# A change to a kernel

A Trainium2 kernel in raw Bass. Each change is traced through the code before it is run; then its result is given, and at the end why.

## The inputs

From the reference program:

~~~python
D_MODEL = 1024
BATCH = 1
SEQ = 256
DEPTH = 2
CHUNK = 64
Q_BLOCK = 128
SSD_HEADS = 16
SSD_HEAD_DIM = 64
SSD_INNER = SSD_HEADS * SSD_HEAD_DIM
SSD_GROUPS = 2
SSD_STATE = 128
SSD_CONV = 4
SSD_CONV_DIM = SSD_INNER + 2 * SSD_GROUPS * SSD_STATE
SB_HEADS = 8
SB_HEAD_DIM = 64
SB_WIDTH = SB_HEADS * SB_HEAD_DIM
MLA_HEADS = 8
MLA_Q_RANK = 256
MLA_KV_RANK = 128
MLA_NOPE = 64
MLA_ROPE = 32
MLA_V = 64
ROPE_THETA = 10000.0
FOX_HEADS = 8
FOX_HEAD_DIM = 64
FOX_WIDTH = FOX_HEADS * FOX_HEAD_DIM
EVEN_IN = SSD_INNER + SSD_CONV_DIM + SSD_HEADS + 3 * SB_WIDTH
EVEN_OUT = SSD_INNER + SB_WIDTH
ODD_IN = MLA_Q_RANK + MLA_KV_RANK + MLA_ROPE + 3 * FOX_WIDTH + FOX_HEADS
ODD_OUT = MLA_HEADS * MLA_V + FOX_WIDTH
MOE_GROUPS = 4
MOE_EXPERTS_PER_GROUP = 4
MOE_EXPERTS = MOE_GROUPS * MOE_EXPERTS_PER_GROUP
MOE_TOP_K = 2
MOE_FF = 256
DEEPNORM_ALPHA = (2.0 * DEPTH) ** 0.25
DEEPNORM_BETA = (8.0 * DEPTH) ** -0.25
LN_EPS = 1e-5
RMS_EPS = 1e-6
N_EVEN = (DEPTH + 1) // 2
def setup_inputs(seed=0):
    out = dict(first_inputs(seed))
    for name, value in second_inputs(seed + 1).items():
        if name != "x":
            out[name + "_2"] = value
    return out
def setup_inputs(seed=0):
    import zlib
    import numpy as np
    out = dict(_drawn_inputs(seed))
    spreads = {}
    factors = {'ev_d_skip': 6.202,
     'ev_norm_g': 2.96,
     'od_q_norm_g': 8.0,
     'od_kv_norm_g': 8.0,
     'moe_b_group': 8.0,
     'moe_b_expert': 4.306,
     'l1_da_q_norm_2': 3.183,
     'l1_da_k_norm_2': 3.714,
     'l1_da_lambda_q1_2': 2.964,
     'l1_da_lambda_q2_2': 3.185,
     'l1_da_subln_2': 3.279,
     'l1_moe_norm_2': 3.969}
    for name, (base, spread) in spreads.items():
        noise = np.random.default_rng([zlib.crc32(name.encode()), seed]).standard_normal(out[name].shape)
        drawn = base * np.exp(spread * noise) if base else spread * noise
        out[name] = __import__('jax').numpy.asarray(drawn.astype(out[name].dtype))
    for name, factor in factors.items():
        out[name] = (out[name] * factor).astype(out[name].dtype)
    return out
~~~

## The kernel

This version passes the check below. Parts that the changes do not touch are left out, as marked.

~~~python
import math
import numpy as np
import concourse.bass as bass
from concourse import mybir
F32 = mybir.dt.float32
F32R = mybir.dt.float32r
I32 = mybir.dt.int32
U32 = mybir.dt.uint32
ALU = mybir.AluOpType
ACT = mybir.ActivationFunctionType
AX = mybir.AxisListType.X
P = 128
D = 1024
S = 256
T = S // P
DC = D // P
SSD_H, SSD_P, SSD_G, SSD_N = 16, 64, 2, 128
SSD_INNER = SSD_H * SSD_P
CONV_K = 4
CONV_DIM = SSD_INNER + 2 * SSD_G * SSD_N
# ... lines 21 to 23 left out
SB_W = SB_H * HD
# ... lines 25 to 43 left out
PW = 4096
# ... lines 45 to 51 left out
def piece_plan():
# ... lines 53 to 61 left out
    q0 = o + CONV_DIM + SSD_H
    even = [("q", "feat", columns("ev_w_in", q0, q0 + 512), 512), ("k", "feat", columns("ev_w_in", q0 + 512, q0 + 1024), 512),
            ("v", "tok", columns("ev_w_in", q0 + 1024, q0 + 1536), 512),
# ... lines 65 to 133 left out
def build(nc, w, out):
    sems = {}
    def sem(name):
        if name not in sems:
            sems[name] = nc.alloc_semaphore(name)
        return sems[name]
# ... lines 140 to 166 left out
    UNITS = {"m0": MOE_GRP, "m1": MOE_GRP, "m2": MOE2_E}
    SLOTS_MOVED, SUMS_MOVED, moves = {}, {}, 5
    for t, n in UNITS.items():
        SLOTS_MOVED[t] = moves + 2 + (4 if t == "m2" else 2) + 1
        SUMS_MOVED[t] = moves = SLOTS_MOVED[t] + n
    CONST_ALL = 4
    CHOICES = {"m0": 1, "m1": 1, "m2": 2}
# ... lines 174 to 180 left out
    psum = [nc.alloc_psum_tensor(f"bank{i}", [P, 512], F32).ap() for i in range(8)]
    par, par_at = {}, 0
    par_all = sb("par_all", [P, sum(int(np.prod(shape)) for _, shape in PARAMETERS)])
    for k, (name, shape) in enumerate(PARAMETERS):
# ... lines 185 to 208 left out
    for k, (t, plan, outs) in enumerate((("ev", even_pieces, even_out), ("od", odd_pieces, odd_out),
# ... lines 210 to 212 left out
    for k, t in enumerate(("ev", "m0", "od", "m1", "sg", "ff", "da", "m2")):
# ... lines 214 to 216 left out
    ROUTER = {"m0": 0, "m1": 1, "m2": 2}
    NEXT = {"m0": "od", "m1": "sg", "ff": "da"}
    FROM_OUT, FROM_UNITS = ((6, 7), (4, 5)), ((3, 4), (5, 6))
    TURN_BANK = {"m0": FROM_OUT, "m1": FROM_OUT, "m2": FROM_OUT, "ff": FROM_OUT, "od": FROM_UNITS, "sg": FROM_UNITS,
                 "da": ((2, 7), (3, 4))}
    TILES = [slice(j * P, (j + 1) * P) for j in range(T)]
# ... lines 223 to 229 left out
    for t, plan, outs in (("ev", even_pieces, even_out), ("od", odd_pieces, odd_out), ("sg", sg_pieces, sg_out),
                          ("da", da_pieces, da_out)):
        for k, (_, _, n, _) in enumerate(plan):
            released[n] = ("pj_split", 4 * (FIRST_P[t] + k + 1))
        for k, n in enumerate(outs):
# ... lines 235 to 333 left out
    def rms_scale(src, junk, n):
        for j in range(T):
            vlink(V.tensor_tensor_reduce(out=junk, in0=src[:, j, :], in1=src[:, j, :], scale=1.0, scalar=0.0,
# ... lines 337 to 339 left out
    def keep_busy_tensor(bank, n):
        for _ in range(n):
            nc.tensor.matmul(psum[bank][:, 0:P], ident, upto, start=True, stop=True)
# ... lines 343 to 367 left out
    def x_lo_tile_vector(t, j):
        for b in range(2):
            V.wait_ge(sem("x_hi_ready"), 4 * MIXER[t] + 2 * j + b + 1)
            cs = slice(4 * b, 4 * b + 4)
            V.tensor_tensor(xm_lo[:, cs, TILES[j]], turned(t, j, b) if t == "od" else xT[:, cs, TILES[j]],
                            xm_hi[:, cs, TILES[j]].bitcast(F32), ALU.subtract).then_inc(sem("x_split"), 1)
    def x_hi_tiles_scalar(act, t):
        for j in range(T):
            for b in range(2):
                cs = slice(4 * b, 4 * b + 4)
# ... lines 378 to 390 left out
    PLANS = {"ev": even_pieces, "od": odd_pieces, "sg": sg_pieces, "da": da_pieces}
    def x_lo_vector(t, b):
        V.wait_ge(sem("x_hi_ready"), DC // 2 * MIXER[t] + b + 1)
        cs = slice(2 * b, 2 * b + 2)
        V.tensor_tensor(xm_lo[:, cs, :], xT[:, cs, :], xm_hi[:, cs, :].bitcast(F32), ALU.subtract)\
            .then_inc(sem("x_split"), 1)
    def piece_hi_scalar(act, t, n, ks=range(4)):
        if n == len(PLANS[t]):
            return
        _, _, g, cols = PLANS[t][n]
        piece_wait(act, g)
        for k in ks:
# ... lines 403 to 406 left out
            nc.scalar.copy(pj_hi[:, 2 * k:2 * k + 2, 0:cols], piece_ap(g)[:, 2 * k:2 * k + 2, :]).then_inc(sem("pj_hi_ready"), 1)
    def piece_lo_vector(dve, t, n, ks):
        if n == len(PLANS[t]):
            return
        _, _, g, cols = PLANS[t][n]
        for k in ks:
            dve.wait_ge(sem("pj_hi_ready"), 4 * (FIRST_P[t] + n) + k + 1)
            cs = slice(2 * k, 2 * k + 2)
            V.tensor_tensor(pj_lo[:, cs, 0:cols], piece_ap(g)[:, cs, :], pj_hi[:, cs, 0:cols].bitcast(F32),
                            ALU.subtract).then_inc(sem("pj_split"), 1)
    def project_first_tensor(pe, t, first_bank):
        _, _, _, cols = PLANS[t][0]
        turn_tile_tensor(pe, t, 0)
        for j in range(T):
            for k in range(4):
# ... lines 422 to 427 left out
                for c in (2 * k, 2 * k + 1):
                    last = three_products(psum[first_bank + j][:, 0:cols], (xm_hi[:, c, TILES[j]], xm_lo[:, c, TILES[j]]),
                                          (pj_hi[:, c, 0:cols], pj_lo[:, c, 0:cols]), c == 0, c == DC - 1)
# ... lines 431 to 446 left out
    def project_quarter(pe, t, n, k, first_bank):
        _, kind, g, cols = PLANS[t][n]
# ... lines 449 to 451 left out
        for c in (2 * k, 2 * k + 1):
            for half in range(1 if kind == "few" else 2):
                bank = psum[first_bank + half]
                if kind == "few":
                    last = three_products(bank[0:cols, 0:S], (pj_hi[:, c, 0:cols], pj_lo[:, c, 0:cols]),
                                          (xm_hi[:, c, :], xm_lo[:, c, :]), c == 0, c == DC - 1)
                elif kind == "tok":
                    rows_ = slice(half * P, (half + 1) * P)
                    last = three_products(bank[:, 0:cols], (xm_hi[:, c, rows_], xm_lo[:, c, rows_]),
                                          (pj_hi[:, c, 0:cols], pj_lo[:, c, 0:cols]), c == 0, c == DC - 1)
                else:
                    for m in range(2):
                        ws = slice((2 * half + m) * P, (2 * half + m + 1) * P)
# ... lines 465 to 470 left out
    def out_tensor(pe, t, mix, mixT, plan):
# ... lines 472 to 485 left out
        for k, n in enumerate(plan):
# ... lines 487 to 500 left out
        for half in range(2):
# ... lines 502 to 508 left out
        for half in range(2):
# ... lines 510 to 513 left out
    def mixed_features_vector(t, mixT, n_pieces, gain=None):
        for g in range(2 * n_pieces):
            V.wait_ge(sem("mixt_turned"), 2 * FIRST_O[t] + g + 1)
            k, c0 = g // 2, 2 * (g % 2)
            src = psum[4 + g % 2].rearrange("p (c t) -> p c t", c=2)
            dst = mixT[:, k, c0:c0 + 2, :]
            if gain is not None and k < gain.shape[1]:
                ins = V.tensor_tensor(dst, src, over(gain[:, k, c0:c0 + 2], 2, S), ALU.mult)
            else:
                ins = V.tensor_copy(dst, src)
            ins.then_inc(sem("mixt_read"), 1)
    TRI = [(0, 0), (1, 0), (1, 1)]
    def attention_tensor(pe, t, units, logits, probs, probsT, value, dv):
        U0 = FIRST_U[t]
        for u in range(units + 2):
# ... lines 529 to 532 left out
            if 1 <= u <= units:
                v = u - 1
                if v == 0:
                    keep_busy_tensor(6, 5)
# ... lines 537 to 542 left out
            if u >= 2:
# ... lines 544 to 547 left out
                for i, (j, s) in enumerate(TRI):
# ... lines 549 to 551 left out
    def attention_scalar(act, t, units, masked, nbias, probs, sums, probsT):
        U0 = FIRST_U[t]
        for u in range(units + 1):
            if u < units:
# ... lines 556 to 558 left out
                for j, (a, b) in enumerate(((0, 1), (1, 3))):
                    ins = nc.scalar.activation(probs[:, u % 2, a:b, :], masked[:, u % 2, a:b, :], ACT.Exp,
# ... lines 561 to 569 left out
    def attention_vector(t, units, look, masked, nbias, sums, write):
        U0 = FIRST_U[t]
        for u in range(units + 2):
            if u < units:
# ... lines 574 to 577 left out
                for j, (a, b) in enumerate(((0, 1), (1, 3))):
# ... lines 579 to 622 left out
    def routed_gpsimd(pool, t):
        g, r, q0, n = nc.gpsimd, ROUTER[t], FFS[t][2], UNITS[t]
# ... lines 625 to 628 left out
        def gather(u):
            pool.wait_ge(sem("rows_turned"), 2 * (q0 + u))
            g.indirect_dma_start(out=row_x, out_offset=None, in_=token_rows, in_offset=slot_rows(u))\
                .then_inc(sem("rows_fetched"), 16)
        def add_sums(u):
            pool.wait_ge(sem("sums_copied"), q0 - r + u + 1)
# ... lines 635 to 639 left out
        if t == "m2":
            pool.wait_ge(sem("normed"), T)
        g.dma_start(by_tile(token_rows), normed if t == "m2" else h).then_inc(sem("scratch_moved"), 16)
        if t != "m2":
            pool.wait_ge(sem("h_scaled"), r + 1)
        g.dma_start(by_tile(token_sums), h if t == "m2" else scaled).then_inc(sem("scratch_moved"), 16)
# ... lines 646 to 661 left out
    def phases_gpsimd(pool):
# ... lines 663 to 667 left out
        work = {1: "m0", 3: "m1", 5: "ff", 7: "m2"}
# ... lines 669 to 711 left out
    SB_AT = {4 * n + k: i for i, (n, k) in enumerate(((2, 1), (2, 2), (2, 3), (3, 1), (3, 3), (4, 0), (4, 1), (4, 2), (4, 3),
# ... lines 713 to 720 left out
    def sb_slot_tensor(pe, i):
# ... lines 722 to 739 left out
        if i >= 3:
# ... lines 741 to 747 left out
            for b, (j, s) in enumerate(TRI):
# ... lines 749 to 861 left out
    def even_tensor(pe):
# ... lines 863 to 897 left out
        for i, (j, half) in enumerate(((1, 0), (1, 1), (0, 0), (0, 1))):
# ... lines 899 to 924 left out
    def even_evacuate_scalar(act, n):
        A, name = nc.scalar, even_pieces[n][0]
        for half in range(1 if name == "dt" else 2):
            full_wait(act, "ev", half, n)
            bank = psum[2 * (n % 2) + half]
            pair, cs = bank.rearrange("p (c t) -> p c t", c=2), slice(2 * half, 2 * half + 2)
            if name == "q":
                A.mul(sbq_even[0:64, cs, :], pair[0:64], HD ** -0.5)
                ins = A.mul(sbq_odd[64:P, cs, :], pair[64:P], HD ** -0.5)
            elif name == "k":
                ins = A.copy(sbk[:, cs, :], pair)
# ... lines 936 to 939 left out
            elif name == "xbc":
                if n == 6 and half == 0:
                    act.wait_ge(sem("ev_conv_sum"), 4)
                ins = A.copy(xp[:, n % 2, cs, CONV_K - 1:], pair)
# ... lines 944 to 964 left out
    def ssd_scalar(act, g, r):
        base = 4 * g
        def fade(s, bank):
# ... lines 968 to 970 left out
            nc.scalar.activation(decay[:, s], psum[bank].rearrange("p (i l) -> p i l", i=4), ACT.Exp).then_inc(sem("ev_decay"), 1)
# ... lines 972 to 982 left out
    def even_scalar(act):
        A = nc.scalar
        for k in range(4):
            cs = slice(2 * k, 2 * k + 2)
# ... lines 987 to 991 left out
        for n in range(EV_N):
            for k in range(4):
# ... lines 994 to 1004 left out
                if at == 19:
                    A.preload_act_table_set("natural_log_exp_and_others")
                    act.wait_ge(sem("ev_dt"), 1)
                    A.activation(dt_e, dt_e, ACT.Exp).then_inc(sem("ev_dt_terms"), 1)
                    act.wait_ge(sem("ev_dt_terms"), 1)
                    A.activation(dt_e, dt_e, ACT.Ln, bias=1.0).then_inc(sem("ev_dt_terms"), 1)
                    A.activation(a_neg, par["a_log"], ACT.Exp).then_inc(sem("ev_dt_terms"), 1)
                if at == 22:
                    act.wait_ge(sem("ev_cum"), 1)
                    A.activation(carry.rearrange("p a j h -> p (a j h)"), psum[4][:, 0:64], ACT.Exp)\
# ... lines 1015 to 1048 left out
    def ssd_vector(dve, g, r):
        base, heads = 4 * g, slice(8 * g, 8 * g + 8)
        cols, mixed = slice(512 * g, 512 * g + 512), slice(SB_W + 512 * g, SB_W + 512 * g + 512)
# ... lines 1052 to 1059 left out
        if r == 0:
            for j in range(T):
                dve.wait_ge(sem("ev_tok_turned"), 2 * g + j + 1)
                src = by_head(psum[4 + j])
                vlink(V.tensor_tensor(by_head(xdt[:, j, cols]), src, over(dt[:, j, heads], 2, SSD_P), ALU.mult))
                if j == 0:
                    dve.wait_ge(sem("ev_dt_terms"), 4)
                    vlink(V.tensor_tensor(by_head(xdd[:, cols]), by_head(xdt[:, 0, cols]),
                                          over(carry[:, 1, 0, heads], 2, SSD_P), ALU.mult), sem("ev_xdd"))
                vlink(V.tensor_tensor(by_head(ev_mix[:, j, mixed]), src, over(par["d_skip"][:, heads], 2, SSD_P), ALU.mult),
# ... lines 1070 to 1075 left out
        if r == 3:
# ... lines 1077 to 1080 left out
            off = xdd[:, cols]
# ... lines 1082 to 1084 left out
        if r == 4:
            y, off = ev_mix[:, 1, mixed], xdd[:, cols]
# ... lines 1087 to 1169 left out
    tok_hi, tok_lo = parts("tok_hi", T, D), parts("tok_lo", T, D)
# ... lines 1171 to 1175 left out
    pick_t = parts("pick_t", T, P)
    pick_r = parts("pick_r", T, P)
    normed = arena[:, carved[0]:carved[0] + T * D].rearrange("p (j d) -> p j d", j=T)
# ... lines 1179 to 1181 left out
    xg = [(parts_at(f"xg{i}_hi", at, DC, P), parts_at(f"xg{i}_lo", at + 4 * DC * P, DC, P)) for i, at in enumerate((xt_at, tok_at))]
# ... lines 1183 to 1196 left out
    FFS = {"m0": (0, 0, 0, MOE_GRP, 4), "m1": (16, 16, 4, MOE_GRP, 4), "ff": (32, 32, 8, 1, DENSE_FF // BLK),
           "m2": (43, 54, 8, MOE2_E, MOE2_FF // BLK)}
    FF_PHASE = {"m0": 0, "m1": 1, "ff": 2, "m2": 3}
# ... lines 1200 to 1231 left out
        last = make_step(t, u, loops, 1)
# ... lines 1233 to 1238 left out
                unit(side, side, False)
        else:
            with eng.Fori(0, n // 2 - 1) as v:
                for side in range(2):
                    unit(2 * v + side, side, False)
        for side in range(2):
            unit(n - 2 + side, side, side == 1)
    def gate_up_tensor(pe, st, x, pair):
        if pair == 0:
            pe.wait_ge(sem("hid_done"), st["s"] - 1 + CREDIT)
        for k in (2 * pair, 2 * pair + 1):
            pe.wait_ge(sem("gu_split"), GU_PIECES * st["G"] + k + 1 + GU_CREDIT)
            for c in (2 * k, 2 * k + 1):
                last = three_products(psum[st["par"]], x(c), (gu_hi[:, c, :], gu_lo[:, c, :]), c == 0, c == DC - 1)
            last.then_inc(sem("gu_piece"), 1)
    def turn_tensor(pe, st):
        pe.wait_ge(sem("hid_done"), st["s"] + 1 + CREDIT)
        for f in range(2):
            at = st["par"] * BLK + f * P
            last = nc.tensor.transpose(psum[2][:, at:at + P], hid[:, st["par"], f * P:(f + 1) * P], ident)
        last.then_inc(sem("hid_turned"), 1)
    def down_tensor(pe, st, final=False, fs=(0, 1)):
        pe.wait_ge(sem("hidt_split"), st["s"] + 1)
        for f in fs:
            pe.wait_ge(sem(f"down_split{f}"), st["G"] + 1 + DOWN_CREDIT)
            for half in range(2):
                cols = slice(half * 512, (half + 1) * 512)
                last = three_products(psum[3 + 2 * st["tile"] + half],
                                      (hidT_hi[:, st["par"], f, :], hidT_lo[:, st["par"], f, :]),
                                      (dn_hi[:, f, cols], dn_lo[:, f, cols]), st["first"] and f == 0, final and f == 1)
            last.then_inc(sem("down_piece"), 1)
    def gather_matmuls():
        for c in range(DC):
            for j in range(T):
                last = nc.tensor.matmul(psum[5 + c // 4][:, (c % 4) * P:(c % 4 + 1) * P],
                                        ov_rows[:, j, :].rearrange("t (p c) -> t c p", c=DC)[:, c, :],
                                        pick_t[:, j, :].bitcast(F32), start=(j == 0), stop=(j == T - 1))
            if c % 4 == 3:
                yield last
# ... lines 1278 to 1288 stand in the diff
            if c == 0:
                if isinstance(u, int) and u == 0:
                    pe.wait_ge(sem("row_x_ready"), 2 * ROUTER[t] + 2)
                else:
                    pe.wait_ge(sem("rows_fetched"), 16 * (FFS[t][2] - ROUTER[t] + u))
            last = nc.tensor.transpose(psum[5 + c // 4][:, (c % 4) * P:(c % 4 + 1) * P],
                                       row_x.rearrange("t (p c) -> t c p", c=DC)[:, c, :], ident)
            if c % 4 == 3:
                last.then_inc(sem("rows_turned"), 1)
    def pick_turn_tensor():
        for j in range(T):
            last = nc.tensor.transpose(psum[7][:, j * P:(j + 1) * P], pick_t[:, j, :].bitcast(F32), ident)
        return last
    def permute_tensor(pe, signal):
        for j in range(T):
            last = nc.tensor.matmul(psum[7][:, 256:260], pick_t[:, j, :].bitcast(F32), unit_gate[:, j, :],
                                    start=(j == 0), stop=(j == T - 1))
        last.then_inc(signal, 1)
    def scatter_tensor(pe, t, j, banks):
        pe.wait_ge(sem("yg_split"), ROUTER[t] + 1)
        for half in range(2):
            for part, src in enumerate((yg_lo, yg_hi)):
                last = nc.tensor.matmul(psum[banks[half]], pick_r[:, j, :], src[:, half * 512:(half + 1) * 512],
                                        start=(part == 0), stop=(part == 1))
            last.then_inc(sem("scattered"), 1)
    def route_tensor(pe, t, route):
        n = route.shape[2]
        for j in range(T):
            if j or t != "m2":
                turn_tile_tensor(pe, t, j)
            if j:
                keep_busy_tensor(1, 12 if t == "m2" else 4)
            pe.wait_ge(sem("xt_tile"), T * FF_PHASE[t] + j + 1)
            for c in range(DC):
                last = nc.tensor.matmul(psum[0][:, 32 * j:32 * j + n], xT[:, c, TILES[j]], route[:, c, :],
                                        start=(c == 0), stop=(c == DC - 1))
            if j == 0 and t != "m2":
                keep_busy_tensor(1, 10)
        last.then_inc(sem("route_logits"), 1)
        keep_busy_tensor(1, 14 if t == "m2" else 7)
        pe.wait_ge(sem("route_member"), ROUTER[t] + 1)
# ... lines 1330 to 1333 left out
    def dense_tensor(pe):
        pe.wait_ge(sem("xt_split"), 1)
        def x_of(st):
            rows = slice(st["tile"] * P, (st["tile"] + 1) * P)
# ... lines 1338 to 1349 left out
        last = middle(pe, "ff", 0, step, True)
        turn_tensor(pe, last)
        down_tensor(pe, last, True)
    def moe_tensor(pe, t, route):
        route_tensor(pe, t, route)
        q0 = FFS[t][2]
        def x_of(side):
            hi, lo = xg[side]
            return lambda c: (hi[:, c, :], lo[:, c, :])
        def unit(u, side, final):
            q = q0 + u
            x = x_of(side)
            def step(st, prev, following):
                gate_up_tensor(pe, st, x, 0)
                turn_tensor(pe, prev)
                if following is None and not final:
                    rows_turn_tensor(pe, t, u + 1)
                gate_up_tensor(pe, st, x, 1)
                if following is not None or not final:
                    down_tensor(pe, prev)
                    return
                pe.wait_ge(sem("pick_ready"), 2 * ROUTER[t] + 2)
                pick_turn_tensor().then_inc(sem("permuted"), 1)
                down_tensor(pe, prev, fs=(0,))
                turn_tensor(pe, st)
                down_tensor(pe, prev, fs=(1,))
            last = middle(pe, t, u, step, True)
            if final:
                keep_busy_tensor(0, 5)
                down_tensor(pe, last, True)
                keep_busy_tensor(0, 9)
                scatter_tensor(pe, t, 0, (5, 6))
                scatter_tensor(pe, t, 1, (2, 7))
                return
            st, x = make_step(t, u + 1, 0, 0), x_of(1 - side)
            pe.wait_ge(sem("rows_split"), 2 * (q + 1) + 2)
            gate_up_tensor(pe, st, x, 0)
            turn_tensor(pe, last)
# ... lines 1388 to 1401 stand in the diff
        units(pe, t, unit)
        flag = overflow_flag(pe, t)
        overflow_tensor(pe, t, flag)
        if t in NEXT:
            keep_busy_tensor(0, 22)
    def gu_hi_scalar(act, blk, ks):
        for k in ks:
            if k % 2 == 0:
                act.wait_ge(sem(f"gu_landed{blk['slot']}_{k // 2}"), 16 * blk["uses"])
            act.wait_ge(sem("gu_piece"), GU_PIECES * (blk["s"] - 1) + k + 1 + GU_USED)
            nc.scalar.copy(gu_hi[:, 2 * k:2 * k + 2, :], ffw_gu[:, blk["slot"], 2 * k:2 * k + 2, :])\
                .then_inc(sem("gu_hi_ready"), 1)
    def down_hi_scalar(act, blk, f):
        if f == 0:
            act.wait_ge(sem(f"down_landed{blk['slot']}"), 16 * blk["uses"])
        act.wait_ge(sem("down_piece"), DOWN_PIECES * (blk["s"] - 1) + f + 1 + DOWN_USED)
        nc.scalar.copy(dn_hi[:, f, :], ffw_d[:, blk["slot"], f, :]).then_inc(sem("down_hi_ready"), 1)
    def first_weights_scalar(act, t):
        gu_hi_scalar(act, make_step(t, 0, 0, 0), (0, 1, 2, 3))
    def next_piece_scalar(act, t, ks):
        if t in NEXT:
            b0, _, _, n_units, nb = FFS[t]
            act.wait_ge(sem("gu_split"), GU_PIECES * (b0 + nb * n_units) + GU_CREDIT)
            piece_hi_scalar(act, NEXT[t], 0, ks)
    def silu_scalar(act, st):
        act.wait_ge(sem("gu_piece"), GU_PIECES * (st["s"] + 1) + GU_USED)
        act.wait_ge(sem("hid_done"), st["s"] - 1 + CREDIT)
        scale = 1.0 if st["col"] is not None else rstd[:, st["tile"]:st["tile"] + 1]
        nc.scalar.activation(silu_buf[:, st["par"], :], psum[st["par"]][:, 0:BLK], ACT.Silu, scale=scale)\
            .then_inc(sem("silu_done"), 1)
    def hidt_hi_scalar(act, st):
        act.wait_ge(sem("hid_turned"), st["s"] + 1)
        act.wait_ge(sem("down_piece"), DOWN_PIECES * (st["s"] - 1) + DOWN_USED)
        nc.scalar.copy(hidT_hi[:, st["par"]].rearrange("p f t -> p (f t)"),
                       psum[2][:, st["par"] * BLK:(st["par"] + 1) * BLK]).then_inc(sem("hidt_hi_ready"), 1)
    def row_x_scalar(act, t):
        for half in range(2):
            act.wait_ge(sem("gathered"), 2 * ROUTER[t] + half + 1)
            nc.scalar.copy(row_x[:, half * 512:(half + 1) * 512], psum[5 + half]).then_inc(sem("row_x_ready"), 1)
# ... lines 1441 to 1448 left out
        for half in range(2):
# ... lines 1450 to 1454 left out
        for half in range(2):
            nc.scalar.copy(yg_hi[:, half * 512:(half + 1) * 512], psum[3 + half]).then_inc(sem("yg_hi_ready"), 1)
    def pickr_scalar(act, t):
        act.wait_ge(sem("permuted"), 2 * ROUTER[t] + 2)
        nc.scalar.copy(pick_r.rearrange("p j t -> p (j t)"), psum[7][:, 0:2 * P]).then_inc(sem("pickr_ready"), 1)
    def ff_scalar(act, t):
        q0 = FFS[t][2]
# ... lines 1462 to 1466 left out
        else:
            if t != "m2":
                features_tile_scalar(act, t, 0)
            for j in range(T):
                if t == "m2":
                    act.wait_ge(sem("normed"), j + 1)
                else:
                    tile_wait(act, t, j)
                nc.scalar.copy(tok_hi[:, j, :], (normed if t == "m2" else h)[:, j, :]).then_inc(sem("tok_hi_ready"), 1)
            if t != "m2":
                features_tile_scalar(act, t, 1)
        def begin(st, following):
            gu_hi_scalar(act, following, (0, 1, 2))
            silu_scalar(act, st)
            gu_hi_scalar(act, following, (3,))
            down_hi_scalar(act, st, 0)
            down_hi_scalar(act, st, 1)
        if t == "ff":
            def step(st, prev, following):
                if st["tile"]:
                    if following is not None:
                        gu_hi_scalar(act, following, (0,))
                    hidt_hi_scalar(act, prev)
                    if following is not None:
                        gu_hi_scalar(act, following, (1, 2))
                    else:
                        next_piece_scalar(act, t, (0, 1))
                    silu_scalar(act, st)
                    if following is not None:
                        gu_hi_scalar(act, following, (3,))
                else:
                    hidt_hi_scalar(act, prev)
                    silu_scalar(act, st)
                    down_hi_scalar(act, st, 0)
                    down_hi_scalar(act, st, 1)
            first = make_step(t, 0, 0, 0)
            silu_scalar(act, first)
            down_hi_scalar(act, first, 0)
            down_hi_scalar(act, first, 1)
            act.wait_ge(sem("rms_ready"), 4)
            hidt_hi_scalar(act, middle(act, t, 0, step))
            next_piece_scalar(act, t, (2, 3))
            return
        if t != "m2":
            act.wait_ge(sem("tok_ready"), T * (ROUTER[t] + 1))
# ... lines 1512 to 1519 stand in the diff
                nxt = following if following is not None else (None if final else make_step(t, u + 1, 0, 0))
                if nxt is not None:
                    gu_hi_scalar(act, nxt, (0,))
                else:
                    next_piece_scalar(act, t, (0,))
                hidt_hi_scalar(act, prev)
                if nxt is None:
                    next_piece_scalar(act, t, (1, 2))
                elif following is None:
                    gu_hi_scalar(act, nxt, (1,))
                    rows_hi_scalar(act, q + 1, 1 - side)
                    gu_hi_scalar(act, nxt, (2,))
                else:
                    gu_hi_scalar(act, nxt, (1, 2))
                silu_scalar(act, st)
                if nxt is not None:
                    gu_hi_scalar(act, nxt, (3,))
                else:
                    next_piece_scalar(act, t, (3,))
                down_hi_scalar(act, st, 0)
                if nxt is None:
                    hidt_hi_scalar(act, st)
                down_hi_scalar(act, st, 1)
                if nxt is None:
                    pickr_scalar(act, t)
            last = middle(act, t, u, step)
            if final:
                sums_hi_scalar(act, t, u, last)
# ... lines 1548 to 1555 stand in the diff
        flag = overflow_flag(act, t)
        overflow_scalar(act, t, flag)
    def ff_gpsimd(pool, t):
        g = nc.gpsimd
        def down_lo(blk):
            pool.wait_ge(sem("down_hi_ready"), DOWN_PIECES * (blk["G"] + 1))
            g.tensor_tensor(dn_lo[:, 1, :], ffw_d[:, blk["slot"], 1, :], dn_hi[:, 1, :].bitcast(F32), ALU.subtract)\
                .then_inc(sem("down_split1"), 1)
        def step(st, prev, following):
            if not st["tile"]:
                down_lo(st)
        if t == "ff":
            down_lo(make_step(t, 0, 0, 0))
            middle(pool, t, 0, step)
    def rest(out, x, hi):
        return V.tensor_tensor(out, x, hi.bitcast(F32), ALU.subtract)
    def gu_lo_vector(dve, blk, ks):
        for k in ks:
            dve.wait_ge(sem("gu_hi_ready"), GU_PIECES * blk["G"] + k + 1)
            rest(gu_lo[:, 2 * k:2 * k + 2, :], ffw_gu[:, blk["slot"], 2 * k:2 * k + 2, :], gu_hi[:, 2 * k:2 * k + 2, :])\
                .then_inc(sem("gu_split"), 1)
    def down_lo_vector(dve, blk, fs=(0,)):
        for f in fs:
            dve.wait_ge(sem("down_hi_ready"), DOWN_PIECES * blk["G"] + f + 1)
            rest(dn_lo[:, f, :], ffw_d[:, blk["slot"], f, :], dn_hi[:, f, :]).then_inc(sem(f"down_split{f}"), 1)
    def first_weights_vector(dve, t):
        gu_lo_vector(dve, make_step(t, 0, 0, 0), (0, 1, 2, 3))
    def next_piece_vector(dve, t, ks):
        if t in NEXT:
            piece_lo_vector(dve, NEXT[t], 0, ks)
    def hidden_vector(dve, st):
        dve.wait_ge(sem("silu_done"), st["s"] + 1)
        up = psum[st["par"]][:, BLK:2 * BLK]
        if st["col"] is None:
            ins = V.scalar_tensor_tensor(out=hid[:, st["par"], :], in0=silu_buf[:, st["par"], :],
                                         scalar=rstd[:, st["tile"]:st["tile"] + 1], in1=up, op0=ALU.mult, op1=ALU.mult)
        else:
            ins = V.scalar_tensor_tensor(out=hid[:, st["par"], :], in0=silu_buf[:, st["par"], :],
                                         scalar=row_gate[:, st["col"]:st["col"] + 1], in1=up, op0=ALU.mult, op1=ALU.mult)
# ... lines 1595 to 1599 left out
    def pick_vector(dve, t, u):
        V.tensor_tensor(pick_t, over(row_index, 1, T), row_of[:, :, bass.ds(u, 1)].to_broadcast([P, T, P]),
                        ALU.is_equal).then_inc(sem("pick_ready"), 1)
    def sums_add_vector(dve, t, j, banks):
        dve.wait_ge(sem("scratch_moved"), 16 * SUMS_MOVED[t])
        for half in range(2):
            dve.wait_ge(sem("scattered"), 4 * ROUTER[t] + 2 * j + half + 1)
            hv = h[:, j, half * 512:(half + 1) * 512]
            V.tensor_tensor(hv, psum[banks[half]], hv, ALU.add).then_inc(sem("scatter_read"), 1)
    def rows_lo_vector(dve, q, side):
        hi, lo = xg[side]
        for k in range(2):
            dve.wait_ge(sem("rows_hi_ready"), 2 * q + k + 1)
            rest(lo[:, 4 * k:4 * k + 4, :].rearrange("p c t -> p (c t)"), psum[5 + k],
                 hi[:, 4 * k:4 * k + 4, :].rearrange("p c t -> p (c t)")).then_inc(sem("rows_split"), 1)
    def row_gate_vector(dve, t, u, s):
        n = FFS[t][4] if FFR[t] else 1
        dve.wait_ge(sem("hid_done"), s + CREDIT)
        if isinstance(u, int) and u == 0:
            dve.wait_ge(sem("permuted"), 2 * ROUTER[t] + 1)
            gate, src = row_gate, psum[7][:, 256:260]
        else:
            dve.wait_ge(sem("scratch_moved"), 16 * SLOTS_MOVED[t])
            gate, src = row_gate[:, 0:n], slots[:, bass.ds(u, 1), 1:1 + n].rearrange("p a n -> p (a n)")
        V.tensor_copy(gate, src).then_inc(sem("rowgate_ready"), 1)
    def sums_lo_vector(dve, t):
        for half in range(2):
            dve.wait_ge(sem("yg_hi_ready"), 2 * ROUTER[t] + half + 1)
            cols = slice(half * 512, (half + 1) * 512)
            last = rest(yg_lo[:, cols], psum[3 + half], yg_hi[:, cols])
        last.then_inc(sem("yg_split"), 1)
    def ff_vector(dve, t):
        b0, s0, q0, n_units, nb = FFS[t]
# ... lines 1633 to 1660 left out
        def unit(u, side, final):
            q = q0 + u
# ... lines 1663 to 1700 left out
        dve.wait_ge(sem("rowgate_ready"), q0 + 1)
# ... lines 1702 to 1706 left out
        dve.wait_ge(sem("scatter_read"), 4 * (ROUTER[t] + 1))
        overflow_vector(dve, t, flag)
    def load_gate_up(sp, t, n, dst, landed):
        blk = w[f"gate_up_{t}"][bass.ds(n, 1)].rearrange("a p c n -> p (a c) n")
        for half in range(2):
            cs = slice(half * DC // 2, (half + 1) * DC // 2)
# ... lines 1713 to 1716 left out
    def load_piece_half(sp, n, half):
# ... lines 1718 to 1721 left out
        cols = slice(half * width // 2, (half + 1) * width // 2)
        sp.dma_start(piece_flat(n)[:, cols], piece_source(n)[:, cols]).then_inc(sem(f"piece_landed{n % PSLOTS}"), 16)
    def ff_sync(sp, t, early_pieces=None):
        b0, _, q0, n_units, nb = FFS[t]
# ... lines 1726 to 1747 left out
        mixer = {"m0": "ev", "m1": "od", "ff": "sg", "m2": "da"}[t]
# ... lines 1749 to 1759 left out
        if t == "m2":
# ... lines 1761 to 1774 left out
    def overflow_flag(eng, t):
        eng.wait_ge(sem("route_flag"), 2 * ROUTER[t] + 1)
        return eng.value_load(flags[0:1, ROUTER[t]:ROUTER[t] + 1], min_val=0, max_val=1)
# ... lines 1778 to 1785 left out
    def overflow_sync(sp, t, flag):
        b0, s0, q0, n_units, nb = FFS[t]
# ... lines 1788 to 1838 left out
    def overflow_vector(dve, t, flag):
        n_units, nb = FFS[t][3], FFS[t][4]
        done, pe = sem(f"ov_dve_{t}"), sem(f"ov_pe_{t}")
        with dve.If(flag > 0):
            with dve.Fori(0, n_units) as u:
# ... lines 1844 to 1849 left out
                cols = gates[:, :, bass.ds(4 * u, 4)] if nb == 4 else gates[:, :, bass.ds(u, 4)]
                step(V.tensor_copy(unit_gate, cols), 0, 3)
                V.memset(ov_y, 0.0)
                V.tensor_scalar(pick_t[:, 0, :], row_index, unit_row[:, 0:1], None, ALU.is_equal)
                step(V.tensor_scalar(pick_t[:, 1, :], row_index, unit_row[:, 1:2], None, ALU.is_equal), 0, 4)
                dve.wait_ge(pe, ov_at("pe", t, u, 0, 2))
                for k in range(2):
                    src = psum[5 + k].rearrange("p (c t) -> p c t", c=4)
                    step(V.tensor_copy(ov_x[:, 4 * k:4 * k + 4, :], src), 0, 5 + k)
                step(V.tensor_copy(pick_r.rearrange("p j t -> p (j t)"), psum[7][:, 0:2 * P]), 0, 7)
                V.tensor_copy(row_gate, psum[7][:, 256:260]).then_inc(done, 1)
                def block_of(b):
# ... lines 1862 to 1867 left out
                    for half in range(2):
                        cols = slice(half * 512, (half + 1) * 512)
                        step(V.scalar_tensor_tensor(out=ov_y[:, cols], in0=psum[3 + half], scalar=row_gate[:, col:col + 1],
                                                    in1=ov_y[:, cols], op0=ALU.mult, op1=ALU.add), b, 11 + half)
# ... lines 1872 to 1876 left out
    FFR = {"m0": True, "m1": True, "m2": False}
# ... lines 1878 to 1881 left out
    r_e = tiny(T, 12)
# ... lines 1883 to 1887 left out
    def tok_lo_vector(dve, t, j):
        dve.wait_ge(sem("tok_hi_ready"), T * ROUTER[t] + j + 1)
        rest(tok_lo[:, j, :], (normed if t == "m2" else h)[:, j, :], tok_hi[:, j, :]).then_inc(sem("tok_ready"), 1)
# ... lines 1891 to 1896 left out
    def route_vector(dve, t, bias):
        grouped = FFR[t]
        n = 4 if grouped else MOE2_E
        cols = 20 if grouped else MOE2_E
        group = member[:, :, 0:4]
        chosen = r_one[:, :, 0:n] if grouped else member
        if grouped:
            vlink(V.memset(member[:, :, 4:8], 0.0))
            vlink(V.memset(r_e[:, :, 8:12], 0.0))
        else:
            vlink(V.memset(gates[:, :, 8:16], 0.0))
        dve.wait_ge(sem("route_logits"), ROUTER[t] + 1)
        src = psum[0][:, 0:32 * T].rearrange("p (j n) -> p j n", j=T)[:, :, 0:cols]
        if grouped:
            vlink(V.tensor_tensor(logit, src, over(bias, 1, T), ALU.add))
            first_max(logit[:, :, 0:4], 4, r_m, group, sem("route_member"))
            vlink(V.tensor_tensor(r_e[:, :, 0:4], logit[:, :, 0:4], r_m.to_broadcast([P, T, 4]), ALU.subtract))
            for j in range(T):
                vlink(V.tensor_tensor(r_tmp[:, j], logit[:, j, 4:20].rearrange("p (g e) -> p g e", g=4),
                                      over(group[:, j, :], 2, 4), ALU.mult))
                vlink(V.tensor_reduce(out=r_sel[:, j, 0:4], in_=r_tmp[:, j].rearrange("p g e -> p e g"), axis=AX,
                                      op=ALU.add))
            vals = r_sel[:, :, 0:4]
        else:
            vlink(V.tensor_tensor(r_sel, src, over(rstd, 2, n), ALU.mult))
            vals = r_sel
        def best_two(*done):
            first_max(vals, n, r_m, r_one[:, :, 0:n])
            vlink(V.scalar_tensor_tensor(out=r_two[:, :, 0:n], in0=r_one[:, :, 0:n], scalar=NEG, in1=vals,
                                         op0=ALU.mult, op1=ALU.add))
            first_max(r_two[:, :, 0:n], n, r_g, r_sc[:, :, 0:n])
            vlink(V.tensor_tensor(chosen, r_one[:, :, 0:n], r_sc[:, :, 0:n], ALU.add), *done)
        def exponents():
            vlink(V.tensor_tensor(r_e[:, :, 4:4 + n], vals, r_m.to_broadcast([P, T, n]), ALU.subtract))
            if not grouped:
                vlink(V.tensor_copy(r_e[:, :, 0:4], r_e[:, :, 4:8]), sem("route_masked"))
            else:
                V.sem_inc(sem("route_masked"), 1)
# ... lines 1935 to 1945 stand in the diff
        vlink(V.tensor_reduce(out=r_sum[:, 0], in_=r_sc[:, 0, :], axis=AX, op=ALU.max))
        if grouped:
            best_two()
            exponents()
        slot_index_vector(t)
        rows_lo_vector(dve, FFS[t][2], 0)
        vlink(V.tensor_scalar(r_sum[:, 0], r_sum[:, 0], SLOTS + 0.5, None, ALU.is_gt))
        vlink(V.tensor_copy(flags[:, ROUTER[t]:ROUTER[t] + 1], r_sum[:, 0]), sem("route_flag"))
        dve.wait_ge(sem("route_exp"), ROUTER[t] + 1)
        vlink(V.tensor_tensor(r_two[:, :, 0:n], r_e[:, :, 4:4 + n], chosen, ALU.mult))
        vlink(V.tensor_reduce(out=r_sum, in_=r_two[:, :, 0:n], axis=AX, op=ALU.add))
        vlink(V.reciprocal(r_sum, r_sum))
        vlink(V.tensor_tensor(r_two[:, :, 0:n], r_two[:, :, 0:n], r_sum.to_broadcast([P, T, n]), ALU.mult))
        if grouped:
            vlink(V.tensor_reduce(out=r_g, in_=r_e[:, :, 0:4], axis=AX, op=ALU.add))
            vlink(V.reciprocal(r_g, r_g))
            vlink(V.tensor_tensor(r_two[:, :, 0:4], r_two[:, :, 0:4], r_g.to_broadcast([P, T, 4]), ALU.mult))
            for j in range(T):
                vlink(V.tensor_tensor(gates[:, j, :].rearrange("p (g e) -> p g e", g=4), over(group[:, j, :], 2, 4),
                                      over(r_two[:, j, 0:4], 1, 4), ALU.mult))
        else:
            vlink(V.tensor_copy(gates[:, :, 0:8], r_two))
        vlink(V.tensor_copy(unit_gate, gates[:, :, 0:4]), sem("first_gates"))
        slot_gates_vector(t)
    def of_choice_vector(t, values, out, *done):
        part = s_part[:, :, 0:CHOICES[t], :]
        vlink(V.tensor_tensor(part, s_hot[:, :, 0:CHOICES[t], :], over(values, 2, CHOICES[t]), ALU.mult))
        vlink(V.tensor_reduce(out=out, in_=part, axis=AX, op=ALU.add), *done)
    def slot_index_vector(t):
        n = UNITS[t]
        row, ranks, index = (x[:, :, 0:CHOICES[t]] for x in (s_row, s_rank, slot_index))
        if FFR[t]:
            vlink(V.tensor_copy(s_hot[:, :, 0, :], member))
        else:
            vlink(V.tensor_copy(s_hot[:, :, 0, :], r_one))
            vlink(V.tensor_tensor(s_hot[:, :, 1, :], member, r_one, ALU.subtract))
        of_choice_vector(t, row_of, row)
        of_choice_vector(t, over(rank, 1, T), ranks)
# ... lines 1984 to 1990 left out
    def routed_tiles_vector(dve, t, i):
# ... lines 1992 to 1998 left out
        for j in range(T):
            tok_lo_vector(dve, t, j)
# ... lines 2001 to 2038 left out
    def odd_tensor(pe):
# ... lines 2040 to 2059 left out
        for j in range(T):
# ... lines 2061 to 2063 left out
            for half, (a, b) in enumerate(((0, 512), (512, MLA_H * MLA_K))):
# ... lines 2065 to 2077 left out
        for n in range(8):
            src = (q_cat, k_cat)[n // 4]
            if n >= 6:
                pe.wait_ge(sem(f"turned_read{n % 2}"), 1)
            for i in range(4):
                hd, j = 2 * (n % 4) + i // 2, i % 2
                last = nc.tensor.transpose(psum[n % 6][0:MLA_K, i * P:(i + 1) * P], src[:, j, hd, :], ident)
            last.then_inc(sem("od_cat_turned"), 1)
        for half in range(2):
# ... lines 2087 to 2100 left out
    def head_ones(first, odd):
        rows = slice(first, first + 32)
        return over(ident[rows, first + odd:first + FOX_H:2], 2, S)
    def odd_scalar(act):
# ... lines 2105 to 2111 left out
        A.activation(f_e, f_e, ACT.Exp).then_inc(sem("od_f_terms"), 1)
# ... lines 2113 to 2151 left out
    def odd_vector(dve):
# ... lines 2153 to 2169 left out
        for i, (a, b) in enumerate(((0, Q_RANK), (Q_RANK, C_ALL))):
# ... lines 2171 to 2180 left out
        for j in range(T):
            for i, (a, b) in enumerate(((0, Q_RANK), (Q_RANK, C_ALL))):
# ... lines 2183 to 2273 left out
    def sg_tensor(pe):
# ... lines 2275 to 2289 left out
        for i in range(4):
            pe.wait_ge(sem("mixt_read"), 2 * FIRST_O[t] + 2 * i + 2)
            lo = so_lo if i < 3 else so_last
            for j in range(T):
# ... lines 2294 to 2296 left out
                def product(c, half):
                    cols = slice(half * 512, (half + 1) * 512)
                    at = 512 * i + S * (c % 2) + j * P
                    return three_products(psum[2 * j + half], (sgt_hi[:, i, c, TILES[j]], sgt_lo[:, c // 2, at:at + P]),
                                          (so_hi[:, c, cols], lo[:, c, cols]), i == 0 and c == 0, i == 3 and c == 3)
# ... lines 2302 to 2335 left out
    def sg_scalar(act):
        x_hi_tiles_scalar(act, "sg")
        for n in range(8):
# ... lines 2339 to 2346 left out
            dst, cols = (sg_v if n < 4 else sg_mix), slice((n % 4) * 512, (n % 4 + 1) * 512)
            for half in range(2):
                full_wait(act, "sg", half, n)
                nc.scalar.activation(dst[:, half, cols], psum[2 * (n % 2) + half], ACT.Gelu_apprx_tanh,
                                     scale=rstd[:, half:half + 1]).then_inc(sem(f"bank{half}_read"), 1)
            if n < 4:
                for half in range(2):
# ... lines 2354 to 2356 left out
                    nc.scalar.activation(sg_junk, sg_v[:, half, cols], ACT.Square, accum_out=sg_sums[:, half, n:n + 1])\
# ... lines 2358 to 2366 left out
    def sg_gate_vector(dve, i):
        cols = slice(512 * i, 512 * (i + 1))
# ... lines 2369 to 2459 left out
                                     op0=ALU.mult, op1=ALU.mult), sem("normed"))
    def moe_second_vector(dve):
# ... lines 2462 to 2465 left out
        features_tile_vector("m2", 0, gain, sem("xt_tile"))
# ... lines 2467 to 2470 left out
        features_tile_vector("m2", 1, gain, sem("xt_tile"))
        tok_lo_vector(dve, "m2", 0)
        normed_tile_vector(1)
        route_vector(dve, "m2", None)
        ff_vector(dve, "m2")
# ... lines 2476 to 2514 left out
    def da_step_tensor(pe, first, i):
# ... lines 2516 to 2532 left out
        if i >= 2:
# ... lines 2534 to 2540 left out
            head = slice((u // 2) * P, (u // 2 + 1) * P)
            for b, (j, s) in enumerate(TRI):
# ... lines 2543 to 2560 left out
    def da_tensor(pe):
# ... lines 2562 to 2590 left out
        keep_busy_tensor(6, 9)
# ... lines 2592 to 2594 left out
        for j in range(T):
            for half in range(2):
                last = da_out_tensor(1, j, half, range(4))
                last.then_inc(sem("out_half"), 1)
                if j and half == 0:
                    turn_tile_tensor(pe, "m2", 0)
    def da_turned_parts(n, g):
        o = DA_MAPS.index(n)
        src = psum[(6, 4)[o // 2] + g].rearrange("p (c t) -> p c t", c=2)
        cs = slice(4 * (n % 2) + 2 * g, 4 * (n % 2) + 2 * g + 2)
        gain = par["da_columns"][:, n // 2:n // 2 + 1]
        if n < 2:
            return [(da_q_even[0:64, cs, :], src[0:64], gain[0:64]), (da_q_odd[64:P, cs, :], src[64:P], gain[64:P])]
        return [(da_kT[:, cs, :], src, gain)]
    def da_step_scalar(act, first, i):
        if i < 8:
# ... lines 2611 to 2614 left out
            for j, (a, b) in enumerate(((0, 1), (1, 3))):
                ins = nc.scalar.activation(da_probs[:, u % 2, a:b, :], da_masked[:, u % 2, a:b, :], ACT.Exp,
# ... lines 2617 to 2625 left out
    def da_evacuate_scalar(act, n):
# ... lines 2627 to 2638 left out
        if name == "q":
            for j, bank in enumerate((b0, b1)):
                A.mul(da_qk[:, j, 8 * (n // 3):8 * (n // 3) + 8, :].rearrange("p m d -> p (m d)"), bank, rstd[:, j:j + 1])\
                    .then_inc(sem(f"bank{j}_read"), 1)
    def da_turned_scalar(act, o):
        act.wait_ge(sem("da_qk_turned"), 2 * o + 1)
        for dst, src, gain in da_turned_parts(DA_MAPS[o], 0):
            last = nc.scalar.mul(dst, src, gain)
        last.then_inc(sem("turned_read0"), 1)
    def da_scalar(act):
# ... lines 2649 to 2662 left out
        first_weights_scalar(act, "m2")
# ... lines 2664 to 2672 left out
    def da_heads_end_vector(dve, n):
        m = DA_MAPS[DA_ROUND[n]]
        dve.wait_ge(sem("root_found"), da_asked[n])
        maps = slice(8 * m, 8 * m + 8)
# ... lines 2677 to 2692 left out
    def da_setup_scalar(act):
# ... lines 2694 to 2698 left out
        A.activation(lam_sum, lam_sum, ACT.Exp).then_inc(sem("da_terms"), 1)
# ... lines 2700 to 2720 left out
    def da_setup_end_vector(dve):
# ... lines 2722 to 2724 left out
        for i, name in enumerate(("da_q_norm", "da_k_norm")):
# ... lines 2726 to 2734 left out
    def da_mask_vector(dve, u):
# ... lines 2736 to 2739 left out
        for j, (a, b) in enumerate(((0, 1), (1, 3))):
# ... lines 2741 to 2744 left out
    def da_write_vector(dve, u):
# ... lines 2746 to 2748 left out
        src = psum[7][:, (u % 2) * 2 * P:(u % 2 + 1) * 2 * P].rearrange("p (j d) -> p j d", j=T)
        if u % 2 == 0:
            vlink(V.tensor_tensor(da_first, src, scale, ALU.mult), sem("at_written"))
            return
        n = u // 2
        head = slice(n * P, (n + 1) * P)
        vlink(V.tensor_tensor(da_mix[:, :, head], src, scale, ALU.mult), sem("at_written"))
# ... lines 2756 to 2770 left out
    def da_turned_vector(dve, o):
        dve.wait_ge(sem("da_qk_turned"), 2 * o + 2)
        for dst, src, gain in da_turned_parts(DA_MAPS[o], 1):
            last = V.tensor_scalar(dst, src, gain, None, ALU.mult)
# ... lines 2775 to 2784 left out
    def da_vector(dve):
# ... lines 2786 to 2819 left out
        first_weights_vector(dve, "m2")
    block = nc.Block()
    with block as block:
        @block.sync
        def _(sp):
# ... lines 2825 to 2827 left out
            for k in range(4):
                cols = slice(k * PW // 4, (k + 1) * PW // 4)
                sp.dma_start(piece_flat(0)[:, cols], piece_source(0)[:, cols]).then_inc(sem(f"first_landed{k}"), 16)
# ... lines 2831 to 2849 left out
            ff_sync(sp, "m2")
# ... lines 2851 to 2858 left out
        def _(pe):
# ... lines 2860 to 2867 left out
            moe_tensor(pe, "m2", par["route_w2"])
        @block.scalar
        def _(act):
# ... lines 2871 to 2877 left out
            ff_scalar(act, "m2")
# ... lines 2879 to 2901 left out
def feed_forward_arrays(inputs):
    weights = {t: [inputs[f"moe_w_{m}"][i] for m in ("gate", "up", "down")] for i, t in enumerate(("m0", "m1"))}
    weights["ff"] = [inputs[f"l0_ffn_w_{m}_2"][None] for m in ("gate", "up", "down")]
    weights["m2"] = [inputs[f"l1_moe_w_{m}_2"] for m in ("gate", "up", "down")]
# ... lines 2906 to 2935 left out
~~~

## The check

Each version is built for the chip and then run in the instruction-level simulator with its race detector on. The run must end, and the outputs must be finite and agree with the reference within bounds. A version can fail by a data race, a semaphore race, a deadlock, NaN or inf, wrong values, a read of memory that it has not written, or a refusal by the build. The simulator fills memory that was never written with NaN and refuses most reads of bytes that still belong to an earlier tile.

## Change 1, to the kernel above

~~~diff
--- before.py
+++ after.py
@@ -1278,11 +1278,14 @@
     def gather_tensor(pe, t):
         pe.wait_ge(sem("pick_ready"), 2 * ROUTER[t] + 1)
         for half in range(2):
-            cols = slice(half * 512, (half + 1) * 512)
             for j in range(T):
-                for part, src in enumerate((tok_lo, tok_hi)):
-                    last = nc.tensor.matmul(psum[5 + half], pick_t[:, j, :], src[:, j, cols],
-                                            start=(j == 0 and part == 0), stop=(j == T - 1 and part == 1))
+                nc.tensor.matmul(psum[5 + half], pick_t[:, j, :], tok_hi[:, j, half * 512:(half + 1) * 512],
+                                 start=(j == 0), stop=False)
+        pe.wait_ge(sem("tok_ready"), T * (ROUTER[t] + 1))
+        for half in range(2):
+            for j in range(T):
+                last = nc.tensor.matmul(psum[5 + half], pick_t[:, j, :], tok_lo[:, j, half * 512:(half + 1) * 512],
+                                        start=False, stop=(j == T - 1))
             last.then_inc(sem("gathered"), 1)
     def rows_turn_tensor(pe, t, u):
         for c in range(DC):
@@ -1388,14 +1391,13 @@
             gate_up_tensor(pe, st, x, 1)
             down_tensor(pe, last, True)
         keep_busy_tensor(1, 5 if t == "m2" else 3)
-        pe.wait_ge(sem("tok_ready"), T * (ROUTER[t] + 1))
         gather_tensor(pe, t)
         keep_busy_tensor(1, 4)
         rows_turn_tensor(pe, t, 0)
-        keep_busy_tensor(1, 8)
-        pe.wait_ge(sem("rows_split"), 2 * q0 + 2)
+        keep_busy_tensor(1, 6)
         st = make_step(t, 0, 0, 0)
         for pair in range(2):
+            pe.wait_ge(sem("rows_split"), 2 * q0 + pair + 1)
             gate_up_tensor(pe, st, x_of(0), pair)
         pe.wait_ge(sem("first_gates"), ROUTER[t] + 1)
         permute_tensor(pe, sem("permuted"))
@@ -1512,8 +1514,9 @@
             for j in range(T):
                 ins = nc.scalar.activation(scaled[:, j, :], h[:, j, :], ACT.Copy, scale=ALPHA)
             ins.then_inc(sem("h_scaled"), 1)
-        act.wait_ge(sem("route_masked"), ROUTER[t] + 1)
-        nc.scalar.activation(r_e, r_e, ACT.Exp).then_inc(sem("route_exp"), 1)
+        def route_exp():
+            act.wait_ge(sem("route_masked"), ROUTER[t] + 1)
+            nc.scalar.activation(r_e, r_e, ACT.Exp).then_inc(sem("route_exp"), 1)
         def unit(u, side, final):
             q = q0 + u
             def step(st, prev, following):
@@ -1548,8 +1551,12 @@
                 return
             step(make_step(t, u + 1, 0, 0), last, make_step(t, u + 1, 0, 1))
             sums_copy_scalar(act, t, u, last)
+        if t == "m2":
+            route_exp()
         row_x_scalar(act, t)
         rows_hi_scalar(act, q0, 0)
+        if t != "m2":
+            route_exp()
         nc.scalar.preload_act_table(ACT.Silu)
         begin(make_step(t, 0, 0, 0), make_step(t, 0, 0, 1))
         units(act, t, unit)
@@ -1935,11 +1942,12 @@
         if not grouped:
             best_two(sem("route_member"))
             exponents()
-            tok_lo_vector(dve, t, 1)
         dve.wait_ge(sem("route_rows"), 2 * ROUTER[t] + 1)
         rows = psum[7][:, 0:16].rearrange("p (j n) -> p j n", j=T)
         vlink(V.tensor_tensor(row_of, rows, member, ALU.mult))
         pick_vector(dve, t, 0)
+        if not grouped:
+            tok_lo_vector(dve, t, 1)
         dve.wait_ge(sem("route_rows"), 2 * ROUTER[t] + 2)
         counts = psum[4][:, 0:16].rearrange("p (j n) -> p n j", j=T)
         vlink(V.tensor_reduce(out=r_sc[:, 0, :], in_=counts, axis=AX, op=ALU.add))
~~~

### Trace

1. Diff inventory.
- `gather_tensor`: the four products per bank (5 and 6) are reordered, with `tok_hi` first and `tok_lo` second, and the `tok_ready` wait now sits between them.
- `moe_tensor`: the earlier `tok_ready` wait is removed. `keep_busy_tensor(1, 8)` becomes 6. The `rows_split` wait is split per pair.
- `ff_scalar`: the `route_masked` wait and the Exp on `r_e` move into `route_exp()`. It is called before `row_x_scalar` for m2, and after `rows_hi_scalar` for m0 and m1.
- `route_vector`: for m2, `tok_lo_vector(dve, t, 1)` moves from before the `route_rows` wait to after `pick_vector`.

2. Accumulation in banks 5 and 6. Bank 5 receives hi j=0 (start=True), hi j=1, then, after bank 6's hi pair, lo j=0 and lo j=1 (stop=True). Bank 6 follows the same pattern. `first_mm` clears bits only in its own 2 KiB bank, so bank 6's start does not disturb bank 5's open group; the Trainium skill's PSUM page says this. Nothing else on PE writes 5 or 6 in between. There are four products per bank as before, and only the rounding order differs. `last.then_inc(sem("gathered"), 1)` stays inside the second half loop, giving two increments, which match `2 * ROUTER[t] + half + 1`. The removed `cols` has its expression written out in both loops. This is sound.

3. `rows_split` per pair, with q0=8 for m2. Pair 0 waits for 17, and pair 1 for 18. `gate_up_tensor` with pair 0 takes k=0,1, so c=0..3. `rows_lo_vector` with k=0 writes `lo[:, 0:4, :]` after `rows_hi_ready` >= 2*8+1, which covers the hi part too. Pair 1 takes c=4..7, written by k=1. Each wait covers exactly what its pair reads. Both increments come from DVE in order. The `keep_busy` work targets bank 1 and the gate/up work bank 0 for par 0. DVE's read of the logits in bank 0 precedes `pick_ready`, so that access is ordered.

4. Does the moved `route_exp` close a cycle?
- m0/m1: ACT waits `gathered`, then `rows_turned`, then `route_masked`. DVE, after `pick_vector`, runs `best_two()`, `exponents()`, `slot_index_vector` and `rows_lo_vector`, which needs `rows_hi_ready` from ACT. Only afterwards does it wait on `route_exp`. PE gathers on `pick_ready` and `tok_ready`, neither of which needs the Exp. PE's gate/up work needs `rows_split`, which comes before DVE's `route_exp` wait. `first_gates` follows it, and ACT has reached `route_exp()` by then. No cycle is found.
- m2: DVE increments `route_masked` in `exponents()`, before the pick. ACT's Exp then precedes `row_x_scalar`, and nothing before it depends on `gathered`.
- `r_e` between `exponents()` and the Exp: the printed DVE lines write only `r_sc`, `r_sum`, `row_of`, `tok_lo`, `flags` and the like. The count of `route_exp` remains one per router.

5. `tok_hi` for m0/m1. PE now reads `tok_hi[:, j, :]` after only `pick_ready >= 2 * ROUTER[t] + 1`. The writer is ACT: `nc.scalar.copy(tok_hi[:, j, :], ...).then_inc(sem("tok_hi_ready"), 1)`. Is there a path from ACT to PE? In `routed_tiles_vector`, `for j in range(T): tok_lo_vector(dve, t, j)` waits `tok_hi_ready` for both tiles on DVE. Its call site is left out, but its name and place put it ahead of `route_vector`; on that order the DVE wait for 2*ROUTER+2 precedes `pick_vector`, so `pick_ready` carries the ordering.

6. `tok_hi` for m2 (ROUTER 2). In `moe_second_vector`, `tok_lo_vector(dve, "m2", 0)` waits `tok_hi_ready` >= 5. Then `normed_tile_vector(1)` produces the second normed tile, and `route_vector` begins. ACT's second copy waits `normed` >= 2 and raises `tok_hi_ready` to 6. Before the change, DVE's `tok_lo_vector(dve, t, 1)` waited for 6 ahead of the pick, and PE also waited `tok_ready` >= 6. Now:
- DVE: `best_two`, `exponents`, wait `route_rows` (from PE), `row_of`, `pick_vector` giving `pick_ready`, and only then `tok_hi_ready` >= 6.
- PE: wait `pick_ready` >= 5, then hi j=0 and hi j=1 for bank 5, reading `tok_hi[:, 1, 0:512]`, likewise bank 6, and only then `tok_ready` >= 6.
So the read of tile 1 comes ahead of the only wait that covers its write.

7. Could another chain order ACT's copy of tile 1 before that read? On PE, `xt_tile` is signalled by DVE's `features_tile_vector("m2", 1, gain, sem("xt_tile"))`, before `normed_tile_vector(1)`. `route_member` comes from DVE, and `route_logits` and `route_rows` from PE. ACT's later increment `route_exp` is awaited by DVE only after `rows_lo_vector`. Hence no printed wait by PE, or by DVE between the second `normed` and `pick_ready`, reaches ACT's completion. The bodies at 1330 to 1333 and of `first_max` are left out; the printed uses show no ACT product there. Elapsed time favours ACT, since routing on DVE is long, but that is not ordering: the engines are independent and unsynchronised except by semaphores.

8. `tok_lo` tile 1. It is written after `tok_hi_ready` >= 6, and PE's lo products wait `tok_ready` >= 6. This is ordered. `xg[1]` lies over `tok_at`, but its first write follows `rows_turned` for unit 1, after the gather on PE, and DVE's `tok_lo` reads precede `tok_ready`. That reuse is covered.

9. Weighing. The reordered accumulation, the split `rows_split` and the moved Exp all hold. The fault is in m2: ACT's write of `tok_hi[:, 1, :]` and PE's first pass over it share no ordering edge, because both `tok_ready` and DVE's `tok_hi_ready` wait moved past `pick_ready`. The values would probably be right by timing, so the race detector's report on that SBUF buffer is the expected first failure. The residual doubt lies in the lines left out.

Verdict before the run: it fails with a data race (chance of passing: 17 in 100).

### Result

The version failed with a data race.

~~~text
RaceCondition: Single-core race (core 0)
READ(tok_hi_57) without proper synchronization with prior op WRITE(tok_hi_57) which is Activation instruction #864, but this READ is only synchronized with Activation instructions through #863.
Prior Instruction I-10925 : ACT TensorCopy wait:S[normed]>=2 out=[dt.float32r@tok_hi_57_set+1024:[[2048, 128], [1, 1024]]] in=[dt.float32@arena_set+19968:[[22312, 128], [1, 1024]]]  update:S[tok_hi_ready]++1
Current Instruction I-7231 :  PE Matmult out=[dt.float32@bank5_set:[[512, 128], [1, 512]]] in=[dt.float32r@tok_hi_57_set+1024:[[2048, 128], [1, 512]], dt.float32r@pick_t_63_set+128:[[256, 128], [1, 128]]] start_tensor_calc=False stop_tensor_calc=False tile_size=(128, 128) tile_position=(0, 0) 
~~~

## Trying a fix

Step 6 found this fault: `I-10925`, ACT `#864`, writes `tok_hi_57_set+1024`, and PE's `I-7231` reads it into `bank5`, synchronized only through `#863`. PE needs its own `tok_hi_ready` wait before the hi products; restoring either moved line would undo the intended early start.

~~~diff
--- before.py
+++ after.py
@@ -1278,4 +1278,5 @@
     def gather_tensor(pe, t):
         pe.wait_ge(sem("pick_ready"), 2 * ROUTER[t] + 1)
+        pe.wait_ge(sem("tok_hi_ready"), T * (ROUTER[t] + 1))
         for half in range(2):
             for j in range(T):
~~~

For m2 the new wait asks for 6, which ACT's second copy supplies before `route_exp()` and `row_x_scalar`, so neither a cycle nor a wrong count appears. The `tok_lo` products keep their `tok_ready` wait. The remaining risk is a second race hidden by the first, in the moved Exp, the earlier bank 5 and 6 writes or the split `rows_split` wait. The printed waits cover these, so passing is likely. Chance of passing: 90 in 100.

The patched version passed the check.

The run confirms that the ordering is repaired in the simulator; the patched version was not run on a chip. The patch cures the fault, yet tile 0's hi products now also wait for tile 1's copy, where a wait of `T * ROUTER[t] + j + 1` per tile would do. "PE needs its own" is too strong: a DVE wait before `pick_vector` would also serve. "The printed waits cover these" leaned on left-out bodies for banks 5 and 6.

## Why change 1 failed

The deciding rule, from the Trainium skill's overview, is that engines are ordered only by semaphores. Before the change two chains covered the second tile of `tok_hi` in m2: DVE's `tok_lo_vector(dve, t, 1)` stood ahead of `pick_vector`, and PE waited for `tok_ready` before any gather product.

On a chip PE could read tile 1 before it is written and gather stale values for its rows; this was not run on a chip.

The trace in hindsight. Steps 6 and 7 decided the case, and both hold: the first found the read ahead of its wait, the second looked for another chain and found none in print. The counts of `tok_hi_ready`, `tok_ready` and `rows_split` recount as traced.

Step 5 rested on the unprinted call order around `routed_tiles_vector`. Step 7 leaned on unprinted bodies, a doubt the result settles for this pair. Step 4's ACT wait on `rows_turned` lies in the unprinted body of `rows_hi_scalar`. The patched version keeps the split `rows_split` waits, the moved Exp and the reordered products, so those drew no complaint in the simulator; none was tested alone.

To carry over. When a wait on a derived buffer's semaphore is moved later so that reads of the source buffer can start early, check that some wait still covers every tile of the source. Check too whether the same change moved the step on another engine that carried this order indirectly.
